# A change to a kernel

A Trainium2 kernel in raw Bass. Each change is traced through the code before it is run; then its result is given, and at the end why.

## The inputs

From the reference program:

~~~python
D_MODEL = 1024
BATCH = 1
SEQ = 256
DEPTH = 2
HEAD_DIM = 64
ATTN_WIDTH = D_MODEL // 2
N_Q_HEADS = ATTN_WIDTH // HEAD_DIM
N_KV_HEADS = 2
GQA_GROUP = N_Q_HEADS // N_KV_HEADS
KV_WIDTH = N_KV_HEADS * HEAD_DIM
WINDOW = 128
BLOCK = 128
N_BUCKETS = 32
MAX_DISTANCE = 128
SSM_GROUP_CH = 16
SSM_WIDTH = D_MODEL // 2
SSM_GROUPS = SSM_WIDTH // SSM_GROUP_CH
SSM_STATE = 64
DT_MIN = 1e-3
DT_MAX = 1e-1
N_BRANCHES = 2
IN_COLS = ATTN_WIDTH + 2 * KV_WIDTH + SSM_WIDTH + N_BRANCHES * D_MODEL
D_FF = 2816
N_EXPERTS = 8
TOP_K = 2
D_FF_EXPERT = 3584
N_DENSE = (DEPTH + 1) // 2
N_MOE = DEPTH // 2
PLE_DIM = 256
DEEPNORM_ALPHA = (2 * DEPTH) ** 0.25
DEEPNORM_BETA = (8 * DEPTH) ** -0.25
LN_EPS = 1e-5
NEG_INF = -1e30
kernel_name = "hybrid_swa_s5_moe_deepnorm"
~~~

The reference program's inputs, by name, type and shape:

~~~text
x: float32 [1, 256, 1024]
p: float32 [2, 1, 256, 256]
rel_bias: float32 [32, 8]
w_in: float32 [2, 1024, 3328]
attn_sinks: float32 [2, 8]
ssm_lambda_re: float32 [2, 32, 64]
ssm_lambda_im: float32 [2, 32, 64]
ssm_log_dt: float32 [2, 32]
ssm_b_re: float32 [2, 32, 64, 16]
ssm_b_im: float32 [2, 32, 64, 16]
ssm_c_re: float32 [2, 32, 16, 64]
ssm_c_im: float32 [2, 32, 16, 64]
ssm_d: float32 [2, 512]
w_glu: float32 [2, 512, 512]
b_glu: float32 [2, 512]
w_branch_attn: float32 [2, 512, 1024]
w_branch_ssm: float32 [2, 512, 1024]
w_out: float32 [2, 1024, 1024]
ln1_g: float32 [2, 1024]
ln1_b: float32 [2, 1024]
ffn_w_gate_up: float32 [1, 1024, 5632]
ffn_w_down: float32 [1, 2816, 1024]
moe_router: float32 [1, 1024, 8]
moe_w_gate_up: float32 [1, 8, 1024, 7168]
moe_w_down: float32 [1, 8, 3584, 1024]
ple_w_proj: float32 [2, 256, 1024]
ple_w_gate: float32 [2, 1024, 1024]
ln2_g: float32 [2, 1024]
ln2_b: float32 [2, 1024]
~~~

## The kernel

This version passes the check below. Parts that the changes do not touch are left out, as marked.

~~~python
from contextlib import ExitStack
import numpy as np
import concourse.bass as bass
from concourse import mybir
F32 = mybir.dt.float32
F32R = mybir.dt.float32r
I32 = mybir.dt.int32
U32 = mybir.dt.uint32
ALU = mybir.AluOpType
ACT = mybir.ActivationFunctionType
AX = mybir.AxisListType.X
P = 128
D = 1024
SEQ = 256
DEPTH = 2
KD = D // P
NB = SEQ // P
HEADS, HD, BUCKETS = 8, 64, 32
AW = 512
KA = AW // P
SG, SCH, SST = 32, 16, 64
CL = 4
NC = SEQ // CL
ST = SG * SST // P
DFF, DFE, NE, PLE = 2816, 3584, 8, 256
ALPHA = (2 * DEPTH) ** 0.25
EPS = 1e-5
NEG = -1e30
UNIT = 2048
RING = 6
SPLIT = 3
# ... lines 32 to 38 stand in the diff
DENSE_UNITS = 27
FFN_UNITS = 3 * FSTEPS
EXPERT_UNITS = 6 * ESTEPS
MOE_BASE = 2 * DENSE_UNITS + FFN_UNITS
LAYER_UNITS = DENSE_UNITS + FFN_UNITS
GEMM_GROUPS = 24
UNIT_OF_GROUP = {0: 0, 1: 1, 2: 2, 3: 3, 4: 4, 6: 5, 7: 6, 8: 7, 9: 8, 10: 9, 11: 10, 12: 11, 14: 12, 15: 13, 19: 15, 23: 17}
PLACE_IN_FULL = {5: 1, 13: 2, 16: 3, 17: 4, 18: 5, 20: 6, 21: 7, 22: 8}
# ... lines 47 to 53 stand in the diff
BIAS_W = 3 * P
def constants():
    import math
    c = np.zeros((P, 4 * P + 8), np.float32)
    c[:, 0:P] = np.eye(P)
    c[:, P:2 * P] = np.arange(P)[None, :]
    c[:, 2 * P:3 * P] = np.arange(P)[:, None] < np.arange(P)[None, :]
    c[:, 3 * P:4 * P] = 1.0
    c[:, 4 * P:] = np.arange(8)[None, :]
    hot = np.zeros((BUCKETS + 1, BIAS_W), np.float32)
    for m in range(BIAS_W):
        dist = 2 * P - 1 - m
        if not 0 <= dist < P:
            hot[BUCKETS, m] = NEG
            continue
        half = BUCKETS // 2
        large = half + int(np.float32(np.log(np.float32(max(dist, 1)) / np.float32(half)))
                           / np.float32(math.log(128 / half)) * np.float32(BUCKETS - half))
        hot[dist if dist < half else min(large, BUCKETS - 1), m] = 1.0
    return c, hot
def program(nc, x, xT_in, pT_in, relb, hot_in, const_in, sinks, lre_in, lim_in, ldt_in, bc_in,
            d_in, bglu_in, w_in, w_glu, w_ba, w_bs, w_out, ln_in, w_gu, w_dn, router, moe_gu, moe_dn,
            w_pp, w_pg, bias_scratch, out):
    ctx = ExitStack()
    with ctx:
        BASE, END = 16512, 229344
        top = [0]
        def place(name, shape, dt=F32, at=None):
            n = int(np.prod(shape[1:]))
            if at is None:
                at = top[0]
                top[0] += -(-n // 8) * 8
                assert BASE + 4 * top[0] <= END, (name, top[0])
            return nc.alloc_sbuf_tensor_at(name, shape, dt, offset=BASE + 4 * at)
        def sem(name):
# ... lines 89 to 94 stand in the diff
        lnp = place("lnp", [P, 2, D])
        cst = place("cst", [P, 4 * P + 8])
        small = place("small", [P, 48, 32])
        pT = place("pT", [P, 2, SEQ])
        xT_at = top[0]
        xT = place("xT", [P, KD, SEQ])
        rth, rtl = place("rth", [P, KD, 8], F32R), place("rtl", [P, KD, 8], F32R)
        npass = place("npass", [1, 8], I32)
        posm = place("posm", [P, NB, 2 * NE])
        comb = place("comb", [P, NB, 2 * NE])
        bias = place("bias", [P, HEADS, SEQ])
        arena_at = top[0]
        ARENA = (END - BASE) // 4 - arena_at
        arena = place("arena", [P, ARENA // 8 * 8])
        GIN_AT, PROD_AT, CPOW_AT, SHIFTED_AT, TURNS_AT, RAW_AT = 7936, 12544, 16640, 20736, 24832, 26880
# ... lines 110 to 115 stand in the diff
        gsh, gsl = (place(n, [P, 4, SEQ], F32R, at=arena_at + CPOW_AT + UNIT + i * 4 * SEQ) for i, n in enumerate(("gsh", "gsl")))
        aTh, aTl = (place(n, [P, 4, SEQ], F32R, at=arena_at + GIN_AT + i * 4 * SEQ) for i, n in enumerate(("aTh", "aTl")))
        mTh, mTl = (place(n, [P, KD, SEQ], F32R, at=arena_at + SHIFTED_AT + i * KD * SEQ) for i, n in enumerate(("mTh", "mTl")))
        over = [arena_at]
        def overlay(name, shape, dt=F32):
            t = place(name, shape, dt, at=over[0])
            over[0] += int(np.prod(shape[1:]))
            assert BASE + 4 * over[0] <= END, name
            return t
        xTl = overlay("xTl", [P, KD, SEQ], F32R)
        wh = overlay("wh", [P, SPLIT, UNIT], F32R)
        wl = place("wl", [P, SPLIT, UNIT], F32R, at=arena_at + PROD_AT)
        hidh_at = over[0]
        hidh = overlay("hidh", [P, 2, 512], F32R)
        hidl = overlay("hidl", [P, 2, 512], F32R)
        pTh = place("pTh", [P, 2, SEQ], F32R, at=hidh_at)
        pTl = place("pTl", [P, 2, SEQ], F32R, at=arena_at + RAW_AT)
        pth_at = over[0]
        hth = overlay("hth", [P, 2, 512])
        hga = overlay("hga", [P, 512])
        hff = overlay("hff", [P, 512])
        pth = place("pth", [P, 4, 512], at=pth_at)
# ... lines 138 to 140 left out
        xgh = overlay("xgh", [P, KD, P], F32R)
        xgl = overlay("xgl", [P, KD, P], F32R)
# ... lines 143 to 149 left out
        rt = pT[:, 0, 0:KD * 8].rearrange("p (a b) -> p a b", a=KD)
# ... lines 151 to 153 left out
        at = [0]
        def cut(n, *dims, reset=None):
            if reset is not None:
                at[0] = reset
            v = arena[:, at[0]:at[0] + n]
            at[0] += n
# ... lines 160 to 169 left out
        pr_at = at[0]
        pr = cut(8 * P, 8)
        gin_at = at[0]
        assert gin_at == GIN_AT
        gin = cut(ST * 2 * P, ST, 2)
        local_at = at[0]
        local = cut(ST * 32, ST)
        prod_at = at[0]
# ... lines 178 to 180 left out
        assert at[0] == CPOW_AT
        cpow = cut(2 * ST * CL * 32, 2).rearrange("p r (a t c) -> p r a t c", a=ST, t=CL)
        assert at[0] == SHIFTED_AT
        shifted = cut(ST * SEQ, ST)
        assert at[0] == TURNS_AT
        turns = cut(2 * ST * NC, 2, ST)
        assert at[0] == RAW_AT
        raw = cut(4 * ST * SCH, 4, ST)
        assert at[0] <= ARENA // 8 * 8
# ... lines 190 to 199 left out
        assert at[0] <= 16 * SEQ and BIAS_W <= ST * 32
# ... lines 201 to 206 left out
        sm_d, sm_hb = sm(32, 8), sm(33, 8)
        sink = sm(34, 16)
        stat = small[:, 35, 0:12].rearrange("p (a b) -> p a b", a=2)
        mv, veps, rstd, half_neg = sm(35, 2, 12), sm(35, 1, 14), sm(35, 1, 15), sm(35, 1, 16)
        mx, esk, den, neg_mx = (sm(37, 8, 8 * i) for i in range(4))
        lgt = small[:, 38, 0:16].rearrange("p (a b) -> p a b", a=2)
        top = small[:, 38, 16:32].rearrange("p (a b) -> p a b", a=2)
        selm = small[:, 39, 0:16].rearrange("p (a b) -> p a b", a=2)
        oh = small[:, 33, 8:24].rearrange("p (a b) -> p a b", a=2)
        topf = small[:, 32, 8:24].rearrange("p (a b) -> p a b", a=2)
        gts = sm(35, 6, 20)
        cnt = sm(36, 2, 12)
        psum = ctx.enter_context(nc.psum_tensor("psum", [P, 8, 512], F32))
        bank = [psum[:, i, :] for i in range(8)]
        def halves(b):
            return bank[b][:, :].rearrange("p (a b) -> p a b", a=2)
        OUT_BANKS = (2, 3, 5, 6)
        MAP_BANKS = ((4, 5, 6, 7), (0, 1, 4, 7))
        HIDDEN_BANKS = ((0, 1), (4, 7))
# ... lines 226 to 231 stand in the diff
        hi_ready, lo_ready = sem("unit_hi_ready"), sem("unit_lo_ready")
        xT_hi, xT_lo, pT_hi, pT_lo = sem("xT_hi_ready"), sem("xT_lo_ready"), sem("pT_hi_ready"), sem("pT_lo_ready")
        rt_hi, rt_lo = sem("router_hi_ready"), sem("router_lo_ready")
        hid_full, hid_hi, hT_lo, xg_lo = sem("hidden_product_ready"), sem("hidden_hi_ready"), sem("hiddenT_lo_ready"), sem("gathered_lo_ready")
        prep_in, const_dma, x_dma, bias_dma = sem("prep_landed"), sem("const_landed"), sem("x_landed"), sem("bias_moved")
        angle_dma, table_dma, xT_dma = sem("state_parameters_landed"), sem("bias_tables_landed"), sem("transposed_input_landed")
        powers_ready, bias_banks = sem("powers_ready"), (7, 6, 5, 4)
        lg8 = lg.rearrange("p a (b n) -> p (a b) n", n=P)
        bias_ps, bias_row, bias_out = sem("bias_row_ready"), sem("bias_row_copied"), sem("bias_row_stored")
        pt_dma, ln_dma, rt_dma, out_dma = sem("ple_input_landed"), sem("ln_landed"), sem("router_landed"), sem("out_stored")
        dve_step, pool_step, final_step = sem("vector_step"), sem("pool_step"), sem("vector_final_step")
        exp_in, exp_out = sem("prep_for_scalar"), sem("prep_from_scalar")
        turns_used = sem("turns_used")
        params_ready, turns_ready, raw_dma, zeroed = sem("params_ready"), sem("turns_ready"), sem("state_maps_landed"), sem("zeroed")
        bpow_ready, cpow_ready = sem("input_powers_ready"), sem("output_powers_ready")
        gin_full, gin_ready = sem("input_maps_turned"), sem("input_maps_ready")
        local_full, local_ready, shifted_ready = sem("local_maps_full"), sem("local_maps_ready"), [sem("shifted_by_scalar"), sem("shifted_by_pool")]
        g_full = sem("gemm_group_full")
        g_free = [sem("gemm_bank0_free"), sem("gemm_bank1_free")]
        u_ready, bu_full, bu_free = sem("u_ready"), sem("bu_full"), sem("bu_free")
# ... lines 252 to 270 left out
        block = ctx.enter_context(nc.Block())
        def of_layer(u):
            return (0, u) if u < LAYER_UNITS else (1, u - LAYER_UNITS)
        def ring_slot(u):
            i = of_layer(u)[1]
            return i % MIXER_RING if i < MIXER_UNITS else RING_ORDER[(i - MIXER_UNITS) % RING]
        landing, lands = {}, [0] * RING
        for u in range(MOE_BASE + NE * EXPERT_UNITS):
            lands[ring_slot(u)] += 1
            landing[u] = lands[ring_slot(u)]
        last_in = {ring_slot(u): u for u in range(LAYER_UNITS)}
        def arrived(eng, u, laps=0):
            eng.wait_ge(landed[ring_slot(u)], 16 * landing[u] + laps * 16)
        FIRST = (("g", 0), ("u", 0), ("g", 1))
        STEPS = (("u", 1), ("d", 0)) + tuple(x for j in range(2, ESTEPS) for x in (("g", j), ("u", j), ("d", j - 1)))
        AHEAD = (("g", 0), ("u", 0), ("d", ESTEPS - 1), ("g", 1))
        EXPERT_BASE = MOE_BASE + 2 * len(FIRST)
        order = {x: EXPERT_BASE + 2 * n for n, x in enumerate(STEPS)}
        order_ahead = {x: EXPERT_BASE + 2 * (len(STEPS) + n) for n, x in enumerate(AHEAD)}
        order_first = {x: MOE_BASE + 2 * n for n, x in enumerate(FIRST)}
# ... lines 291 to 299 stand in the diff
            l, i = of_layer(u)
            if MIXER_RING <= i < MIXER_UNITS:
                split_used(eng, u - MIXER_RING)
            elif i < MIXER_RING and l:
                split_used(eng, last_in[i])
            elif i in FREED_BY:
                split_used(eng, l * LAYER_UNITS + FREED_BY[i])
            elif i >= MIXER_UNITS:
                if l:
                    eng.wait_ge(lo_ready, split_index(u - RING) + 1)
                else:
                    split_used(eng, u - RING)
        def parts(u):
            l, i = of_layer(u)
            if i < MIXER_UNITS:
                return hi_place[HI_PLACE[l][i]], ringr[:, ring_slot(u), :]
            return wh[:, u % SPLIT, :], wl[:, u % SPLIT, :] if l else ringr[:, ring_slot(u), :]
        def hi_free(eng, u, laps):
            l, i = of_layer(u)
            if i >= MIXER_UNITS:
                if i >= MIXER_UNITS + SPLIT:
                    split_used(eng, u - SPLIT, laps * RING)
                return
            where = HI_PLACE[l][i]
            before = [j for j in HI_PLACE[l] if j < i and HI_PLACE[l][j] == where]
            if before:
                split_used(eng, l * LAYER_UNITS + max(before))
            elif where == "late":
# ... lines 328 to 335 stand in the diff
            arrived(eng, u, laps)
            hi_free(eng, u, laps)
            eng.activation(parts(u)[0], ring[:, ring_slot(u), :], ACT.Copy).then_inc(hi_ready, 1)
        def make_lo(eng, u, laps=0):
            eng.wait_ge(hi_ready, split_index(u) + 1 + laps * RING)
            hi, lo = parts(u)
            eng.tensor_tensor(lo, ring[:, ring_slot(u), :], hi.bitcast(F32), ALU.subtract).then_inc(lo_ready, 1)
        def group_full(eng, l, g):
            if g in UNIT_OF_GROUP:
                split_used(eng, l * LAYER_UNITS + UNIT_OF_GROUP[g])
            else:
                eng.wait_ge(g_full, 8 * l + PLACE_IN_FULL[g])
        class Chain:
            def __init__(self, eng, s):
                self.eng, self.sem, self.n, self.base = eng, s, 0, 0
            def link(self, ins):
                ins.then_inc(self.sem, 1)
                self.n += 1
                self.eng.wait_ge(self.sem, self.base + self.n)
        def make_turns(eng, link, temps, l):
# ... lines 356 to 358 left out
            for j in range(6):
                k = 1 << j
                n = min(ST, 256 // k)
                for a in range(0, ST, n):
# ... lines 363 to 371 left out
                    eng.tensor_tensor(c_out, c_out, t1, ALU.subtract)
# ... lines 373 to 378 left out
        def input_powers(eng, link, l, temps, n):
# ... lines 380 to 383 left out
            for a in range(0, ST, n):
# ... lines 385 to 387 left out
                for ri, (f1, f2, op) in enumerate(((lr, li, ALU.subtract), (li, lr, ALU.add))):
# ... lines 389 to 393 left out
        def output_maps(eng, link, l, temps):
# ... lines 395 to 401 left out
            eng.tensor_tensor(raw[:, 0], t[0], t[1], ALU.subtract)
# ... lines 403 to 408 left out
        def output_powers(eng, link, l, temps, n, starts):
            for a in starts:
# ... lines 411 to 413 left out
                for ri, (f1, f2, op) in enumerate(((li, lr, ALU.add), (lr, li, ALU.subtract))):
# ... lines 415 to 420 left out
        def shift_inputs(copy, g, quarters, done):
            src = uT.rearrange("p c (m t) -> p c m t", t=CL)
            dst = shifted.rearrange("p (c q) (m t) -> p c q m t", q=4, t=CL)
            for q in quarters:
                for k in range(CL):
                    ins = copy(dst[32 * k:32 * k + 32, 2 * g:2 * g + 2, q, :, k:CL], src[32 * q:32 * q + 32, 2 * g:2 * g + 2, :, 0:CL - k])
            ins.then_inc(done, 1)
        def dense_units(l):
# ... lines 429 to 438 left out
            yield from (krows(w_out[l], k) for k in range(0, KD, 2))
            yield krows(w_pp[l], 0)
            yield from (krows(w_pg[l], k) for k in range(0, KD, 2))
        @block.sync
        def _(sp):
            for row, src in ((LDT, ldt_in), (LIM, lim_in), (LRE, lre_in)):
                sp.dma_start(small[:, row, :], src).then_inc(angle_dma, 16)
            sp.dma_start(xT[:], xT_in.rearrange("(k p) n -> p k n", p=P)).then_inc(xT_dma, 16)
            def load(u, src, slot):
                if not isinstance(u, int):
                    if in_moe[0]:
                        sp.wait_ge(lo_ready, u - RING + 1 - PLAIN_UNITS)
# ... lines 451 to 457 left out
            def small_loads():
                sp.dma_start(raw.rearrange("p a b c -> p (a b c)"), bc_in[0]).then_inc(raw_dma, 16)
                sp.dma_start(cst[:], const_in[:, :]).then_inc(const_dma, 16)
                for dst, src in ((sm_d, d_in), (sm_hb, bglu_in), (sink, sinks)):
                    sp.dma_start(dst, src).then_inc(prep_in, 16)
            def skew_bias():
                sp.wait_ge(bias_row, HEADS)
                sp.dma_start(bias_scratch[:, 0:P, :].rearrange("h q m -> q h m"), rows).then_inc(bias_out, 16)
                sp.wait_ge(bias_out, 16)
                flat = bias_scratch.rearrange("h q m -> h (q m)")[:, P - 1:P - 1 + P * (BIAS_W - 1)]
                sp.dma_start(bias[:], flat.rearrange("h (q m) -> q h m", m=BIAS_W - 1)[:, :, 0:SEQ]).then_inc(bias_dma, 16)
            u = 0
            for l in range(DEPTH):
                for src in dense_units(l):
                    load(u, src, ring_slot(u))
                    u += 1
                    if u == 1:
                        sp.dma_start(relb_sb[0:BUCKETS + 1], relb).then_inc(table_dma, 16)
                        sp.dma_start(hot_sb[0:BUCKETS + 1], hot_in).then_inc(table_dma, 16)
                    if u == 2:
# ... lines 478 to 483 stand in the diff
                    dn = w_dn.rearrange("(k p) n -> p k n", p=P)
                    def hidden(u, i, first):
                        load(u, gu[:, :, bass.ds(i * 256, 256)], ring_slot(first))
                        load(u + 1, gu[:, :, bass.ds(DFF + i * 256, 256)], ring_slot(first + 1))
                    def down(u, i, first):
                        load(u, dn[:, bass.ds(i * 2, 2), :], ring_slot(first))
                    hidden(u, 0, u)
                    split_used(sp, MIXER_UNITS)
                    sp.dma_start(raw.rearrange("p a b c -> p (a b c)"), bc_in[1]).then_inc(raw_dma, 16)
                    hidden(u + 2, 1, u + 2)
                    down(u + 4, 0, u + 4)
                    hidden(u + 5, 2, u + 5)
                    down(u + 7, 1, u + 7)
                    u += 8
                    with sp.Fori(1, FSTEPS // 2) as m:
                        v = u + (m - 1) * 6
                        hidden(v, 2 * m + 1, u)
                        down(v + 2, 2 * m, u + 2)
                        hidden(v + 3, 2 * m + 2, u + 3)
# ... lines 503 to 510 left out
            def expert_units(kind, j, e, u, shift=0):
                for n in range(2):
                    if kind == "d":
                        src = dn[:, bass.ds(e * (DFE // P) + j * 4 + 2 * n, 2), :]
                    else:
                        c = j * 512 + (DFE if kind == "u" else 0)
                        src = gu[:, bass.ds(e * KD + 4 * n, 4), c:c + 512]
                    load(u + n + shift, src, ring_slot(u + n))
            for (kind, j), u in order_first.items():
# ... lines 520 to 522 left out
            with sp.Fori(0, more) as it:
                e, after, shift = it % NE, (it + 1) % NE, it * EXPERT_UNITS
                for (kind, j), u in order.items():
                    expert_units(kind, j, e, u, shift)
                for (kind, j), u in order_ahead.items():
                    expert_units(kind, j, e if kind == "d" else after, u, shift)
            for (kind, j), u in order_last.items():
# ... lines 530 to 535 left out
        def _(pe):
# ... lines 537 to 540 left out
            def product(dst, ah, al, u, rows, k, c, n, first, last):
                bh, bl = weights(u, rows, k, c, n)
                pe.matmul(dst, ah, bh, start=first, stop=False, skip_group_check=True)
                pe.matmul(dst, ah, bl, start=False, stop=False, skip_group_check=True)
                return pe.matmul(dst, al, bh, start=False, stop=last, skip_group_check=True)
            def product_by_column(dst, bh, bl, u, rows, k, c, first, last):
                ah, al = weights(u, rows, k, c, P)
                pe.matmul(dst, ah, bh, start=first, stop=False, skip_group_check=True)
                pe.matmul(dst, ah, bl, start=False, stop=False, skip_group_check=True)
                return pe.matmul(dst, al, bh, start=False, stop=last, skip_group_check=True)
# ... lines 551 to 585 left out
                                           start=(ri == 0), stop=(ri == 1), skip_group_check=True)
                mm.then_inc(local_full, 1)
            def turn_local(l):
                pe.wait_ge(local_ready, 2 * l + 1)
                for c in range(4):
                    mm = pe.transpose(bank[7][:, c * P:(c + 1) * P], ltmp[:, c * P:(c + 1) * P], ident)
                mm.then_inc(local_full, 1)
            def gather_half(ps, half):
                for k in range(4):
                    for b in range(NB):
                        dc = 4 * half + k
                        mm = pe.matmul(ps[:, k * P:(k + 1) * P], xb[:, b, dc * P:(dc + 1) * P], pick[:, b, :],
                                       start=(b == 0), stop=(b == NB - 1))
                mm.then_inc(x_full, 1)
            pe.wait_ge(xT_dma, 16)
            for l in range(DEPTH):
                U, G = l * LAYER_UNITS, l * GEMM_GROUPS
                state = {"u": U, "g": G}
                if l:
                    pe.wait_ge(xI_lo, 4)
# ... lines 606 to 612 stand in the diff
                        w = slot(u, KD)
                    b = open_group(g)
# ... lines 615 to 622 stand in the diff
                    state["u"], state["g"] = u + 1, g + 1
                def turn_values():
                    b = open_group(state["g"])
                    pe.wait_ge(const_dma, 16)
                    pe.wait_ge(v_ready, l + 1)
                    for t in range(NB):
                        mm = pe.transpose(b[:, t * P:(t + 1) * P], vt[:, t, :], ident)
                    mm.then_inc(g_full, 1)
                    state["g"] += 1
                def input_states(b):
                    n = 2 * l + b
                    pe.wait_ge(gin_ready, 8 * (l + 1))
                    for s in shifted_ready:
                        pe.wait_ge(s, n + 1)
                    if b:
                        pe.wait_ge(bu_free, n)
                    for i in range(8):
                        u4 = shifted[:, 8 * b + i].rearrange("p (m t) -> p m t", t=CL)
                        for ri in range(2):
# ... lines 642 to 664 left out
                def scores(r):
# ... lines 666 to 670 left out
                    for j, h in enumerate(hs):
                        q = HD * (h % 2)
                        if n == 0:
                            dst = bank[5 + j % 2][:, (j // 2) * P:(j // 2 + 1) * P]
                        else:
                            dst = halves(5 + j % 2)[:, j // 2, :]
                        mm = pe.matmul(dst, qT[q:q + HD, h // 2, n * P:(n + 1) * P], kT[q:q + HD, h // 4, 0:(n + 1) * P],
# ... lines 678 to 734 left out
                for m in range(4):
                    if m % 2 == 0:
                        b = open_group(g + m // 2)
                    for k in range(KA):
                        mm = product_by_column(b[:, (m % 2) * SEQ:(m % 2 + 1) * SEQ], gsh[:, k, :], gsl[:, k, :], u, KA, k, m * P,
# ... lines 740 to 746 left out
                def branch(b, c, n):
# ... lines 748 to 751 left out
                    for k in range(KA):
                        mm = product_by_column(b[:, n * SEQ:(n + 1) * SEQ], hi[:, k, :], lo[:, k, :], v, KA, k, (c % 4) * P,
# ... lines 754 to 767 left out
                for c in range(2, KD):
# ... lines 769 to 773 left out
                u, g = u + 4, g + KD
# ... lines 775 to 785 left out
                for i in range(4):
                    pe.wait_ge(lo_ready, split_index(u + i) + 1)
                    pe.wait_ge(m_lo, KD * l + 2 * i + 2)
# ... lines 789 to 811 left out
                if l == 1:
                    pe.wait_ge(rt_lo, 1)
                    pe.wait_ge(pp_read, 3)
                    dst = bank[0][0:NE, 0:SEQ]
                    for k in range(KD):
                        pe.matmul(dst, rth[:, k, :], xTh[:, k, :], start=(k == 0), stop=False)
                        pe.matmul(dst, rtl[:, k, :], xTh[:, k, :], start=False, stop=False)
                        mm = pe.matmul(dst, rth[:, k, :], xTl[:, k, :], start=False, stop=(k == KD - 1))
# ... lines 820 to 837 left out
                by_token_halves(u + 1, 4, OUT_BANKS, xTh, xTl, {1: turn_logits, 2: count_tokens, 3: first_gather})
                u += 5
                pe.wait_ge(pp_read, 2 * (l + 1))
                if l == 0:
                    def up(s, lap, par, free):
                        if free is not None:
                            pe.wait_ge(h_ready, free)
                        for o in range(2):
                            pe.wait_ge(lo_ready, split_index(s + o) + 1 + lap)
                            for f in range(2):
                                for k in range(KD):
                                    mm = product_by_column(bank[HIDDEN_BANKS[par][o]][:, f * SEQ:(f + 1) * SEQ], xTh[:, k, :], xTl[:, k, :],
                                                           s + o, KD, k, f * P, k == 0, k == KD - 1)
# ... lines 851 to 890 left out
            def project(j, o, u, it):
                for kk in (0, 4):
                    pe.wait_ge(lo_ready, split_index(u) + 1 + it * EXPERT_UNITS)
                    for k in range(4):
                        mm = product(bank[HIDDEN_BANKS[j % 2][o]], xgh[:, kk + k, :], xgl[:, kk + k, :], u, 4, k, 0, 512,
                                     kk + k == 0, kk + k == KD - 1)
# ... lines 897 to 943 left out
                pe.wait_ge(ye_ready, it + 1)
                pe.wait_ge(spread_ready, it + 1)
                for o in range(2):
                    pe.matmul(slot_group(x + 1 + o, it)[:, :], spread[:, 0, :], ye[:, o * 512:(o + 1) * 512],
                              start=True, stop=True).then_inc(x_full, 1)
                for o in range(2):
                    pe.matmul(bank[2 + o][:, :], spread[:, 1, :], ye[:, o * 512:(o + 1) * 512],
                              start=True, stop=True).then_inc(spread_full, 1)
            pe.wait_ge(xg_lo, 2)
            project(0, 0, order_first[("g", 0)], 0)
            project(0, 1, order_first[("u", 0)], 0)
            project(1, 0, order_first[("g", 1)], 0)
            pe.wait_ge(pass_ready, 1)
            more = pe.value_load(npass[0:1, 0:1], min_val=NE - 1, max_val=2 * NE - 1)
            with pe.Fori(0, more) as it:
                expert(it, False)
            expert(more, True)
        @block.scalar
        def _(act):
# ... lines 963 to 968 stand in the diff
                    act.wait_ge(bias_ps, h + 1)
                    act.activation(rows[:, h, :], bank[b][:, 0:BIAS_W], ACT.Copy).then_inc(bias_row, 1)
            def copy_maps(l):
                for n in range(8):
                    act.wait_ge(gin_full, 8 * l + n + 1)
                    dst = gin[:, 2 * n:2 * n + 2].rearrange("p a r n -> p (a r n)")
                    act.activation(dst, bank[MAP_BANKS[l][n % 4]][:, :], ACT.Copy).then_inc(gin_ready, 1)
            def copy_local(l, turn):
                act.wait_ge(local_full, 2 * l + turn + 1)
                act.activation(ltmp, bank[7][:, :], ACT.Copy).then_inc(local_ready, 1)
            for l in range(DEPTH):
                G = l * GEMM_GROUPS
                gate = [0]
                def group(g):
                    group_full(act, l, g)
                    return halves(g % 2)
                def early_hi(i):
                    if is_split(l, i):
                        make_hi(act, l * LAYER_UNITS + i)
# ... lines 988 to 1000 left out
                def copy_probs(r):
# ... lines 1002 to 1004 left out
                    for j in range(2):
                        ins = act.activation(pr[:, 4 * j:4 * j + 4, :], bank[5 + j][:, :].rearrange("p (a n) -> p a n", a=4), ACT.Copy)
                    ins.then_inc(pt_ready, 1)
                def copy_attended(r):
# ... lines 1009 to 1012 left out
                    act.activation(aTh[:, c:c + w, n * P:(n + 1) * P], src, ACT.Copy).then_inc(a_ready, 1)
                for g in (0, 1):
                    act.activation(uT[:, 2 * g:2 * g + 2, :], group(g), ACT.Copy).then_inc(u_ready, 1)
# ... lines 1016 to 1022 left out
                    shift_inputs(lambda d, s: act.activation(d, s, ACT.Copy), g, (0, 1), shifted_ready[0])
                for g in (2, 3):
                    src = group(g)
                    act.activation(qT[:, 2 * (g - 2):2 * (g - 1), :], src, ACT.Copy, scale=HD ** -0.5).then_inc(qk_ready, 1)
# ... lines 1027 to 1031 left out
                for kv in range(2):
                    for q in (0, HD):
                        ins = act.activation(kT[q:q + HD, kv, :], group(4)[kv * HD:(kv + 1) * HD, 0, :], ACT.Copy)
                ins.then_inc(qk_ready, 1)
                act.activation(vt.rearrange("p a b -> p (a b)"), group(4)[:, 1, :], ACT.Copy).then_inc(v_ready, 1)
# ... lines 1037 to 1042 left out
                act.activation(vt, bank[1][:, 0:2 * P].rearrange("p (a b) -> p a b", a=2), ACT.Copy).then_inc(qk_ready, 1)
                act.wait_ge(qk_ready, 4 * l + 4)
                act.nop().then_inc(g_free[1], 1)
                if l == 0:
                    act.wait_ge(bias_out, 16)
# ... lines 1048 to 1050 left out
                def gelu_hi(b):
                    act.wait_ge(gelu_ready, 2 * l + b + 1)
                    act.activation(gsh[:, 2 * b:2 * b + 2, :], ga[:, 2 * b:2 * b + 2, :], ACT.Copy, scale=0.5).then_inc(ga_hi, 1)
# ... lines 1054 to 1067 left out
                for b in range(2):
                    act.wait_ge(s_ready, 2 * l + b + 1)
                    act.activation(gsh[:, 2 * b:2 * b + 2, :], sT[:, 2 * b:2 * b + 2, :], ACT.Copy, scale=0.25).then_inc(s_hi, 1)
                early_hi(15), gates(), copy_probs(2), early_hi(16), copy_attended(2), early_hi(17)
                for k in range(KD):
                    act.wait_ge(m_ready, KD * l + k + 1)
                    act.activation(mTh[:, k, :], mtmp[:, k % 2, 2, :], ACT.Copy).then_inc(m_hi, 1)
# ... lines 1075 to 1079 left out
                U = l * LAYER_UNITS + MIXER_UNITS
                early_hi(21)
                act.wait_ge(pt_dma, 16 * (l + 1))
                act.activation(pTh[:], pT[:], ACT.Copy).then_inc(pT_hi, 1)
                make_hi(act, U), make_hi(act, U + 1)
                def turned(b):
                    for q in range(2):
                        act.wait_ge(t_full, 4 * l + 2 * b + q + 1)
                        src = bank[OUT_BANKS[2 * b + q]][:, :].rearrange("p (k n) -> p k n", k=4)
                        act.activation(xTh[:, 4 * q:4 * q + 4, b * P:(b + 1) * P], src, ACT.Copy).then_inc(xT_hi, 1)
                def copy_projection(b):
                    split_used(act, U)
                    act.wait_ge(ln_ready, 2 * NB * l + b + 1)
                    for o in range(2):
                        ins = act.activation(xa[:, b, o * 512:(o + 1) * 512], bank[(0, 1, 4, 7)[2 * b + o]][:, :], ACT.Copy, scale=0.5)
# ... lines 1095 to 1097 left out
                if l == 1:
                    act.wait_ge(rt_dma, 16)
                    act.activation(rth[:], rt, ACT.Copy).then_inc(rt_hi, 1)
# ... lines 1101 to 1109 left out
                if l == 1:
                    for half in range(2):
                        act.wait_ge(x_full, half + 1)
                        act.activation(xgh[:, 4 * half:4 * half + 4, :], bank[GATHER_BANKS[half]][:, :].rearrange("p (a b) -> p a b", a=4),
                                       ACT.Copy).then_inc(xg_ready, 1)
                make_hi(act, U + 6)
                split_used(act, U + 4)
# ... lines 1117 to 1122 left out
                if l == 0:
# ... lines 1124 to 1128 left out
                    def hidden_hi(i, par):
# ... lines 1130 to 1132 left out
                        act.activation(hidh[:, par, :], hff[:], ACT.Copy).then_inc(hid_hi, 1)
# ... lines 1134 to 1150 left out
                    make_hi(act, LAYER_UNITS), make_hi(act, LAYER_UNITS + 1)
                    copy_maps(1), copy_local(1, 0)
                    for i in range(4):
# ... lines 1154 to 1156 left out
                        act.activation(xTh[:, 4 * q:4 * q + 4, b * P:(b + 1) * P], src, ACT.Copy).then_inc(xI_hi, 1)
                    make_hi(act, LAYER_UNITS + 2)
# ... lines 1159 to 1161 left out
            def copy_gathered(x0, it):
                for half in range(2):
                    b = slot_group(x0 + half, it)
                    act.activation(xgh[:, 4 * half:4 * half + 4, :], b[:, :].rearrange("p (a b) -> p a b", a=4),
                                   ACT.Copy).then_inc(xg_ready, 1)
# ... lines 1167 to 1169 left out
            def hidden_tanh(j, it, unit, lap):
                split_used(act, unit + 1, lap)
                act.wait_ge(h_ready, FSTEPS + it * ESTEPS + max(j - 1, 0))
                act.activation(hth[:, j % 2, :], bank[HIDDEN_BANKS[j % 2][0]][:, :], ACT.Tanh, scale=0.5).then_inc(h_th, 1)
            def hidden_hi(i, x, it):
                act.activation(hidh[:, i % 2, :], slot_group(x, it)[:, :], ACT.Copy).then_inc(hT_ready, 1)
            def expert(it, last):
# ... lines 1177 to 1180 left out
                act.activation(spread[:], slot_group(1, it)[:, 0:2 * P].rearrange("p (a b) -> p a b", a=2),
                               ACT.Copy).then_inc(spread_ready, 1)
# ... lines 1183 to 1202 left out
                split_used(act, (order_last if last else order_ahead)[("d", ESTEPS - 1)] + 1, it * EXPERT_UNITS)
                act.activation(ye[:, 0:512], bank[2][:, :], ACT.Copy)
                act.activation(ye[:, 512:1024], bank[3][:, :], ACT.Copy).then_inc(ye_ready, 1)
# ... lines 1206 to 1216 left out
            expert(more, True)
        @block.gpsimd
        def _(pool):
            c = Chain(pool, pool_step)
            c.link(pool.memset(half_neg, -0.5))
            def load_ln(n):
                if n:
                    pool.wait_ge(ln_used, 2 * n)
                pool.dma_start(lnp[:], ln_in[n]).then_inc(ln_dma, 16)
            def zero(*views):
                for v in views:
                    ins = pool.memset(v, 0.0)
                ins.then_inc(zeroed, 1)
            def zero_maps(l):
                zero(bpow.rearrange("p r a k c -> p (r a k c)"))
                zero(cpow.rearrange("p r a t c -> p (r a t c)"), c0[l].rearrange("p r a c -> p (r a c)"))
            def root(n):
                for b in range(NB):
                    pool.wait_ge(var_ready, NB * n + b + 1)
# ... lines 1236 to 1241 stand in the diff
                for g in range(2):
                    pool.wait_ge(u_ready, 2 * l + g + 1)
                    if l:
                        pool.wait_ge(zeroed, 4)
                    shift_inputs(pool.tensor_copy, g, (2, 3), shifted_ready[1])
                split_used(pool, l * LAYER_UNITS + 17)
                load_ln(2 * l)
                pool.wait_ge(pT_lo, l + 1)
                if l == 0:
                    root(0)
                    load_ln(1)
                    split_used(pool, MIXER_UNITS)
                    zero(shifted.rearrange("p a n -> p (a n)"))
                    pool.dma_start(pT[:], pT_in[1].rearrange("(k p) n -> p k n", p=P)).then_inc(pt_dma, 16)
                    pool.wait_ge(res_ready, 1)
                    zero_maps(1)
                    pool.wait_ge(zeroed, 6)
                    pool.wait_ge(raw_dma, 32)
                    temps = [xb[:, 0, 256 * i:256 * i + 256] for i in range(4)]
# ... lines 1261 to 1275 left out
        def _(dve):
            c = Chain(dve, dve_step)
            link = c.link
            def exp_accurate(dst, src, t1, t2, t3):
# ... lines 1280 to 1290 left out
                link(dve.tensor_tensor(dst, t3, t1, ALU.mult))
# ... lines 1292 to 1306 left out
            for j in range(7):
# ... lines 1308 to 1311 left out
                dve.tensor_tensor(sm(PWR + j + 1), sm(K1), sm(K2), ALU.subtract)
# ... lines 1313 to 1326 left out
            dve.tensor_tensor(sm(LAR + 2), sm(LAR + 2), sm(NR), ALU.subtract)
# ... lines 1328 to 1345 left out
            link(dve.tensor_tensor(sm(CIM), sm(CIM), sm(K1), ALU.subtract))
# ... lines 1347 to 1349 left out
            def layer_norm(n, src, dst, b):
# ... lines 1351 to 1356 left out
                link(dve.scalar_tensor_tensor(out=dst[:, b, :], in0=src[:, b, :], scalar=mv[:, 0:1], in1=lnp[:, 0, :],
                                              op0=ALU.subtract, op1=ALU.mult))
                dve.wait_ge(rstd_ready, NB * n + b + 1)
                dve.scalar_tensor_tensor(out=dst[:, b, :], in0=dst[:, b, :], scalar=rstd, in1=lnp[:, 1, :],
# ... lines 1361 to 1378 left out
            def route():
# ... lines 1380 to 1383 left out
                for b in range(NB):
                    link(dve.max(top[:, b, :], lgt[:, b, :]))
                    link(dve.max_index(topi[:, b, :], top[:, b, :], lgt[:, b, :]))
                link(dve.tensor_copy(topf, topi[:]))
                dve.tensor_tensor(gts[:, 0:2], top[:, :, 1], top[:, :, 0], ALU.subtract).then_inc(soft_in, 1)
# ... lines 1389 to 1413 left out
            for l in range(DEPTH):
                G = l * GEMM_GROUPS
                def early_lo(i):
                    if is_split(l, i):
                        make_lo(dve, l * LAYER_UNITS + i)
# ... lines 1419 to 1424 left out
                def scan_states(b, between=None):
# ... lines 1426 to 1439 left out
                    link(dve.tensor_tensor(vw[:, 1, :], prod[:, 2, :], prod[:, 3, :], ALU.subtract))
# ... lines 1441 to 1452 left out
                    dve.tensor_tensor(xs[b][:, 0, :], prod[:, 0, :], prod[:, 1, :], ALU.subtract)
# ... lines 1454 to 1457 left out
                def logits(r):
# ... lines 1459 to 1473 left out
                    dve.tensor_tensor(esk[:, 0:w], sk, mx[:, 0:w], ALU.subtract).then_inc(soft_in, 1)
# ... lines 1475 to 1491 left out
                def attended_lo(r):
# ... lines 1493 to 1496 left out
                    dve.tensor_tensor(aTl[part], bank[7][:, 0:w * P].rearrange("p (c n) -> p c n", c=w), aTh[part].bitcast(F32),
                                      ALU.subtract).then_inc(a_lo, 1)
# ... lines 1499 to 1508 left out
                def gelu_lo(b):
                    dve.wait_ge(ga_hi, 2 * l + b + 1)
                    dve.scalar_tensor_tensor(out=gsl[:, 2 * b:2 * b + 2, :], in0=ga[:, 2 * b:2 * b + 2, :], scalar=0.5,
                                             in1=gsh[:, 2 * b:2 * b + 2, :].bitcast(F32), op0=ALU.mult, op1=ALU.subtract).then_inc(ga_lo, 1)
# ... lines 1513 to 1516 left out
                def gated_lo(b):
                    dve.wait_ge(s_hi, 2 * l + b + 1)
                    dve.scalar_tensor_tensor(out=gsl[:, 2 * b:2 * b + 2, :], in0=sT[:, 2 * b:2 * b + 2, :], scalar=0.25,
                                             in1=gsh[:, 2 * b:2 * b + 2, :].bitcast(F32), op0=ALU.mult, op1=ALU.subtract).then_inc(s_lo, 1)
# ... lines 1521 to 1538 left out
                def merged_lo(k):
                    dve.wait_ge(m_hi, KD * l + k + 1)
                    dve.tensor_tensor(mTl[:, k, :], mtmp[:, k % 2, 2, :], mTh[:, k, :].bitcast(F32), ALU.subtract).then_inc(m_lo, 1)
                for k in range(KD):
# ... lines 1543 to 1547 left out
                    link(dve.scalar_tensor_tensor(out=m[:, 1, :], in0=gth[:, KD + k, :], scalar=1.0, in1=a[:, SEQ:2 * SEQ],
# ... lines 1549 to 1557 left out
                merged_lo(KD - 1)
# ... lines 1559 to 1562 left out
                U = l * LAYER_UNITS + MIXER_UNITS
                dve.wait_ge(pT_hi, l + 1)
                dve.tensor_tensor(pTl[:], pT[:], pTh[:].bitcast(F32), ALU.subtract).then_inc(pT_lo, 1)
                split_used(dve, U - 3)
                make_lo(dve, U)
                for b in range(NB):
                    if b == 0:
                        dve.wait_ge(o_full, 2 * l + 1)
                    else:
                        split_used(dve, U - 1)
# ... lines 1573 to 1578 left out
                if l == 1:
                    dve.wait_ge(rt_hi, 1)
                    dve.tensor_tensor(rtl[:], rt, rth[:].bitcast(F32), ALU.subtract).then_inc(rt_lo, 1)
                for i in range(4):
# ... lines 1583 to 1585 left out
                    dve.tensor_tensor(xTl[part], bank[OUT_BANKS[i]][:, :].rearrange("p (k n) -> p k n", k=4), xTh[part].bitcast(F32),
                                      ALU.subtract).then_inc(xT_lo, 1)
# ... lines 1588 to 1591 left out
                else:
# ... lines 1593 to 1597 left out
                    for half in range(2):
                        dve.wait_ge(xg_ready, half + 1)
                        dve.tensor_tensor(xgl[:, 4 * half:4 * half + 4, :], bank[GATHER_BANKS[half]][:, :].rearrange("p (a b) -> p a b", a=4),
                                          xgh[:, 4 * half:4 * half + 4, :].bitcast(F32), ALU.subtract).then_inc(xg_lo, 1)
# ... lines 1602 to 1613 left out
                def hidden_lo(i, par):
                    dve.wait_ge(hid_hi, i)
                    dve.tensor_tensor(hidl[:, par, :], hff[:], hidh[:, par, :].bitcast(F32), ALU.subtract).then_inc(h_ready, 1)
                    dve.wait_ge(h_ready, i)
                if l == 0:
# ... lines 1619 to 1634 left out
                    make_lo(dve, LAYER_UNITS)
                    for b in range(NB):
                        if b == 0:
                            dve.wait_ge(o_full, 2)
                        else:
                            split_used(dve, LAYER_UNITS - 1)
# ... lines 1641 to 1644 left out
                    for i in range(4):
# ... lines 1646 to 1648 left out
                        dve.tensor_tensor(xIl[part], bank[OUT_BANKS[i]][:, :].rearrange("p (k n) -> p k n", k=4), xTh[part].bitcast(F32),
                                          ALU.subtract).then_inc(xI_lo, 1)
# ... lines 1651 to 1659 left out
            def gathered_lo(x0, n, it):
                for half in range(2):
                    dve.wait_ge(xg_ready, n + half + 1)
                    x = x0 + half
                    dve.tensor_tensor(xgl[:, 4 * half:4 * half + 4, :], bank[5 + x % 2][:, :].rearrange("p (a b) -> p a b", a=4),
                                      xgh[:, 4 * half:4 * half + 4, :].bitcast(F32), ALU.subtract).then_inc(xg_lo, 1)
# ... lines 1666 to 1673 left out
            def hidden_lo(i, x, it):
                dve.wait_ge(hT_ready, it * ESTEPS + i + 1)
                dve.tensor_tensor(hidl[:, i % 2, :], bank[5 + x % 2][:, :], hidh[:, i % 2, :].bitcast(F32),
                                  ALU.subtract).then_inc(hT_lo, 1)
# ... lines 1678 to 1733 left out
def kernel(**inputs):
    import concourse.bacc as bacc
    from concourse.bass_utils import run_bass_kernel_spmd
    a = {k: np.asarray(v) for k, v in inputs.items()}
# ... lines 1738 to 1747 left out
    arrays = {
        "x": a["x"].reshape(SEQ, D),
        "xT": np.ascontiguousarray(a["x"].reshape(SEQ, D).T),
# ... lines 1751 to 1765 left out
    for name, v in arrays.items():
# ... lines 1767 to 1773 left out
~~~

## The check

Each version is built for the chip and then run in the instruction-level simulator with its race detector on. The run must end, and the outputs must be finite and agree with the reference within bounds. A version can fail by a data race, a semaphore race, a deadlock, NaN or inf, wrong values, a read of memory that it has not written, or a refusal by the build. The simulator fills memory that was never written with NaN and refuses most reads of bytes that still belong to an earlier tile.

## Change 1, to the kernel above

~~~diff
--- before.py
+++ after.py
@@ -32,7 +32,7 @@
 FSTEPS = DFF // 256
 ESTEPS = DFE // 512
 MIXER_UNITS = 22
-PLAIN_UNITS = 13
+PLAIN_UNITS = 9
 MIXER_RING = 4
 RING_ORDER = (2, 3, 0, 5, 1, 4)
 FREED_BY = {22: 18, 23: 19, 24: 20, 25: 20, 26: 21, 27: 21}
@@ -47,7 +47,7 @@
 LATE_HI = {12: "ring4", 13: "ring5", 14: "late", 15: "ring4", 16: "ring5", 17: "norm", 18: "ring4", 19: "late", 20: "ring5", 21: "ring4"}
 EARLY_HI = {i: ("ring4", "ring5", "early")[i % 3] for i in range(11)} | {11: "turns"}
 ROUNDS = ((0, range(8)), (1, range(4)), (1, range(4, 8)))
-HI_PLACE = ({i: p for i, p in LATE_HI.items() if i != 13}, EARLY_HI | LATE_HI)
+HI_PLACE = ({i: p for i, p in (EARLY_HI | LATE_HI).items() if i >= PLAIN_UNITS}, EARLY_HI | LATE_HI)
 SLOT_GROUPS = 12
 EARLY = 2
 GELU_C = 0.7978845608028654
@@ -89,6 +89,7 @@
             return ctx.enter_context(nc.semaphore(name))
         ring = place("ring", [P, RING, UNIT])
         ringr = place("ring_split", [P, RING, UNIT], F32R, at=0)
+        xa_at = top[0]
         xa = place("xa", [P, NB, D])
         xb = place("xb", [P, NB, D])
         lnp_at = top[0]
@@ -110,6 +111,7 @@
         LATE_AT = SHIFTED_AT
         xTh = place("xTh", [P, KD, SEQ], F32R, at=xT_at)
         xIl = place("xIl", [P, KD, SEQ], F32R, at=lnp_at)
+        xIh = (place("x0h", [P, KD, SEQ], F32R, at=xa_at), xTh)
         hi_place = {"ring4": ringr[:, 4, :], "ring5": ringr[:, 5, :]}
         for name, where in (("early", arena_at + 8 * SEQ), ("late", arena_at + CPOW_AT), ("norm", lnp_at), ("turns", arena_at + TURNS_AT)):
             hi_place[name] = place("hi_" + name, [P, UNIT], F32R, at=where)[:]
@@ -226,6 +228,7 @@
         GATHER_BANKS = (4, 7)
         landed = [sem(f"unit_landed{i}") for i in range(RING)]
         unit_used = sem("unit_used")
+        x0_hi, x0_lo = sem("first_input_hi_ready"), sem("first_input_lo_ready")
         xI_hi, xI_lo, x_turned = sem("layer_input_hi_ready"), sem("layer_input_lo_ready"), sem("layer_input_turned")
         ga_hi, ga_lo, s_hi, s_lo = sem("gelu_hi_ready"), sem("gelu_lo_ready"), sem("s_hi_ready"), sem("s_lo_ready")
         a_lo, m_hi, m_lo, v_ready = sem("a_lo_ready"), sem("merged_hi_ready"), sem("merged_lo_ready"), sem("values_by_channel_ready")
@@ -291,9 +294,9 @@
         order_last = dict(order) | {("d", ESTEPS - 1): EXPERT_BASE + 2 * len(STEPS)}
         assert 2 * (len(STEPS) + len(AHEAD)) == EXPERT_UNITS
         def is_split(l, i):
-            return l == 1 or i == 12 or i >= 14
+            return l == 1 or i >= PLAIN_UNITS
         def split_index(u):
-            return u - PLAIN_UNITS if u >= 14 else 0
+            return u - PLAIN_UNITS
         def split_used(eng, u, laps=0):
             eng.wait_ge(unit_used, u + 1 + laps)
         def slot_free(eng, u):
@@ -328,8 +331,10 @@
                 eng.wait_ge(y_full, 2 * l + 2)
             elif where == "turns":
                 eng.wait_ge(xs_ready, 2 * l + 2)
-            elif l and where == "norm":
-                split_used(eng, LAYER_UNITS + 13)
+            elif where == "norm":
+                split_used(eng, l * LAYER_UNITS + 13)
+            elif not l and where == "early":
+                eng.wait_ge(bias_out, 16)
             elif l:
                 split_used(eng, last_in[int(where[4:])] if where != "early" else LAYER_UNITS - 1)
         def make_hi(eng, u, laps=0):
@@ -478,6 +483,7 @@
                         small_loads()
                     if u == RING:
                         skew_bias()
+                    if u == 18:
                         sp.dma_start(xa[:], x.rearrange("(b p) d -> p b d", p=P)).then_inc(x_dma, 16)
                 if l == 0:
                     gu = w_gu.rearrange("(k p) n -> p k n", p=P)
@@ -606,7 +612,10 @@
                     pe.wait_ge(gin_ready, 8 * (l + 1))
                 def project(kind):
                     u, g = state["u"], state["g"]
-                    if l:
+                    parted = is_split(*of_layer(u))
+                    if parted:
+                        if not l:
+                            pe.wait_ge(x0_lo, 1)
                         pe.wait_ge(lo_ready, split_index(u) + 1)
                     else:
                         arrived(pe, u)
@@ -615,8 +624,8 @@
                     for t in range(2):
                         dst = b[:, t * SEQ:(t + 1) * SEQ]
                         for k in range(KD):
-                            if l:
-                                mm = product_by_column(dst, xTh[:, k, :], xIl[:, k, :], u, KD, k, t * P, k == 0, k == KD - 1)
+                            if parted:
+                                mm = product_by_column(dst, xIh[l][:, k, :], xIl[:, k, :], u, KD, k, t * P, k == 0, k == KD - 1)
                             else:
                                 mm = pe.matmul(dst, w[:, k, t * P:(t + 1) * P], xT[:, k, :], start=(k == 0), stop=(k == KD - 1))
                     mm.then_inc(unit_used, 1)
@@ -963,6 +972,8 @@
             act.wait_ge(exp_in, 1)
             act.activation(sm(SN), sm(TH), ACT.Sin).then_inc(exp_out, 1)
             act.activation(sm(SH), sm(TH), ACT.Sin, scale=0.5).then_inc(exp_out, 1)
+            act.wait_ge(xT_dma, 16)
+            act.activation(xIh[0][:], xT[:], ACT.Copy).then_inc(x0_hi, 1)
             def copy_rows(turn):
                 for n, b in enumerate(bias_banks):
                     h = 4 * turn + n
@@ -1236,6 +1247,9 @@
                     pool.tensor_tensor(rstd, veps, half_neg, ALU.pow).then_inc(rstd_ready, 1)
             zero_maps(0)
             zero(shifted.rearrange("p a n -> p (a n)"))
+            pool.wait_ge(x0_hi, 1)
+            pool.tensor_tensor(xIl[:], xT[:], xIh[0][:].bitcast(F32), ALU.subtract).then_inc(x0_lo, 1)
+            pool.wait_ge(x0_lo, 1)
             pool.wait_ge(zeroed, 3)
             pool.dma_start(pT[:], pT_in[0].rearrange("(k p) n -> p k n", p=P)).then_inc(pt_dma, 16)
             for l in range(DEPTH):
~~~

### Trace

1. The diff, hunk by hunk.
 - `PLAIN_UNITS` goes from 13 to 9.
 - `HI_PLACE[0]` gains units 9, 10, 11 and 13.
 - `xIh[0]`, named `x0h`, is a float32r view over `xa`.
 - Semaphores `x0_hi` and `x0_lo` are new.
 - `is_split` and `split_index` lose their special cases for 12 and 13.
 - `hi_free` changes its "norm" wait and gains an "early" wait.
 - The load of `xa` moves from after `skew_bias` to `u == 18`.
 - `project` chooses the three-matmul path per unit.
 - Scalar writes `x0h`; Pool writes `xIl` over `lnp`.

2. Counting. Before, layer 0 split units 12, 14, 15, ... with indices 0, 1, 2. Now `u - PLAIN_UNITS` gives 9→0, 10→1, 11→2, 12→3, 13→4, 14→5, 21→12, and 22→13. There is no hole, so `eng.wait_ge(lo_ready, split_index(u) + 1)` for unit 9 asks for 1 and for unit 13 asks for 5. Layer 1's unit 60 has index 51, exactly the number of units 9 to 59. The symbolic load wait `u - RING + 1 - PLAIN_UNITS` shifts by the same constant. Are `early_hi(9)`, `early_hi(13)` and their low halves called in layer 0? Their call lines are partly left out, but the helper tests `if is_split(l, i)` itself and layer 1 needs every unit, so the printed form points to calls common to both layers.

3. High places in layer 0, by hand: 9 ring4, 10 ring5, 11 turns, 12 ring4, 13 ring5, 14 late, 15 ring4, 16 ring5, 17 norm. Unit 9 finds `before` empty and, with `l` zero, falls through with no wait. Is ring slot 4 idle? `ring_slot` gives `i % MIXER_RING`, slots 0 to 3, for the 22 mixer units; slots 4 and 5 are first loaded by FFN units 27 and 25, held by `FREED_BY` 21 and 20. Unit 20 is the last in ring5 and unit 21 the last in ring4, so both are covered. Unit 12 waits for `split_used(9)`, 13 for 10, 15 for 12 and 16 for 13. No place is overwritten while its former occupant is being read.

4. Unit 11 in "turns". `eng.wait_ge(xs_ready, 2 * l + 2)` asks for 2 in layer 0, both scans finished. The region is words 24832 to 26880; `mTl` ends at 24832 and `pTl` starts at 26880. The next writer would be layer 1's turns. Pool's visible layer-1 preparation follows `split_used(pool, MIXER_UNITS)`, which needs unit 22 used and therefore unit 11; the call that makes the turns is left out. "early" belongs to units 2, 5 and 8, which are plain in layer 0, so the new `bias_out` branch is not reached there.

5. `x0h` against the load of `xa`. Both are 2048 words per partition at `xa_at`. The DMA now follows `load(17)`. `slot_free` for 17 calls `split_used(eng, 13)`, a wait for `unit_used` at 14. Unit 13 is the last w_in unit (3328 columns in 256s are 13 units; glu stands at 12), so it is the last `project`. Its increment sits on its last matmul, and matmuls complete in program order by the Trainium skill's TensorE page. Pool's read of `x0h` also precedes it, through `pe.wait_ge(x0_lo, 1)`. The body of `load` is left out where it would call `slot_free`; otherwise the old ring would already be unsafe. In layer 1 `u` starts at 60, so the load occurs once.

6. `xIl` over `lnp`. Writers of `lnp` in order: Pool's subtraction, Scalar's unit-17 high half, `load_ln(0)`. Unit 17 now waits `split_used(eng, l * LAYER_UNITS + 13)`, so unit 13's reads are done; `load_ln` follows `split_used(17)`. Without the widened "norm" branch, unit 17 would have raced unit 13; the diff carries it.

7. First writes. Scalar waits `xT_dma` 16 before copying `xT` to `x0h`; Pool waits `x0_hi` before reading both, which also orders it after the `xT` landing. PE waits `x0_lo`, reached through `x0_hi`. `xT` is overwritten as `xTh` only after layer 0's output products. Every byte PE reads has a writer under that name.

8. Legality. `x0h` is [128, 8, 256] float32r written by an ACTIVATE copy, as `xTh` is. The Pool operands are all SBUF, so its lack of PSUM access does not matter, and the subtraction has DVE's form. PE's `xIh[l][:, k, :]` and `xIl[:, k, :]` are [128, 256]; `dst` is [128, 256], half a bank. Only the first matmul per destination starts it, with two destinations in sequence in one bank: t=0 ends before t=1 starts, so clearing the bits costs nothing. The arithmetic is high·high plus two cross terms, the same as layer 1, so accuracy holds.

9. Deadlock? `skew_bias` holds the sync queue after unit 5 until eight rows are copied. Could Scalar sit in `early_hi(9)`, which needs unit 9 landed, before copying rows? In layer 1 that call waits for unit 6, group 7, which needs bank 1 freed after group 5; that comes from `act.nop().then_inc(g_free[1], 1)`. So the call stands after the nop. Directly below it is `if l == 0: act.wait_ge(bias_out, 16)`, which cannot pass before the rows are copied. Rows therefore come first, and no cycle forms. Scalar's wait on `xT_dma` depends only on an early unconditional DMA. Pool's wait on `x0_hi` comes after its three zeroing increments, so nothing waiting on `zeroed` 3 is blocked.

10. Remaining question: does anything else use `xa` or `lnp` as scratch in the prologue? The layer-0 temporaries on Vector are in left-out lines. The old `xa` load was issued early with no visible wait on Vector, which speaks against `xa`. For `lnp`, whose first write used to be late, the printed lines do not settle it; the printed layer-1 temporaries lie in `xb`. Likewise, no printed line waits on `x_dma`; the consumer of `xa` is the residual, later than unit 13.

11. Weighing. No printed line shows a fault. The riskiest access is the DMA into `xa` over `x0h`, closed by `split_used(eng, u - MIXER_RING)` for unit 17. Behind it is Pool's early write to `lnp`, closed against its printed users by the "norm" wait. The remaining doubt is unseen prologue scratch and the call order of the early halves. The forecast is that the version should pass.

Verdict before the run: it passes the check (chance of passing: 77 in 100).

### Result

The version passed the check.

## Why change 1 passed

A near version failed with a data race:

~~~text
RaceCondition: Serialization hazard (Pool instruction with Q7 core 4 reading SBUF partitions 64-79 then Pool instruction with Q7 core 0 reading SBUF partitions 64-79): the earlier instruction is Pool instruction #11 and engine Pool is only synchronized with Pool instructions through #9 when the current instruction issues; two Q7 cores both reading, or both writing, the same 16 SBUF partitions at the same time can corrupt data and hang the Pool engine (seen on trn2 hardware). Make the Pool engine wait for the earlier instruction's completion before it issues the current one.
Earlier instruction:
[cut]
~~~

From that version to this one:

~~~diff
--- before.py
+++ after.py
@@ -1250,4 +1250,5 @@
             pool.wait_ge(x0_hi, 1)
             pool.tensor_tensor(xIl[:], xT[:], xIh[0][:].bitcast(F32), ALU.subtract).then_inc(x0_lo, 1)
+            pool.wait_ge(x0_lo, 1)
             pool.wait_ge(zeroed, 3)
             pool.dma_start(pT[:], pT_in[0].rearrange("(k p) n -> p k n", p=P)).then_inc(pt_dma, 16)
~~~

The case rests on the message's rule: two Q7 cores must not both read the same 16 SBUF partitions at once, and Pool cores count from the operand's start partition. The skill page on GPSIMD adds that consecutive Pool instructions are no barrier between cores.

The new subtraction reads `xT[:]` and `xIh[0][:]` from partition 0, so core 4 reads partitions 64-79. The next Pool compute in the code is `shift_inputs(pool.tensor_copy, g, (2, 3), shifted_ready[1])`. Its first source is `src[32 * q:32 * q + 32, ...]` with `q` = 2, starting at partition 64, so core 0 reads partitions 64-79.

The only line that differs is `pool.wait_ge(x0_lo, 1)`, which holds Pool until the subtraction completes. Without it, `zeroed` 3 covers only the memsets, and `u_ready` comes from plain units that need no `x0_lo`. The near run reports core 4 and then core 0 on 64-79, with instruction #11 uncovered. The printed part of the message names neither instruction. Memsets read no SBUF, so #11 is the subtraction, the only Pool compute instruction before that copy that reads SBUF; the copy is the first Pool read to start at partition 64.

The version with the wait passed in the simulator. A chip run was not run.

The trace in hindsight. The pass was forecast without reaching its most fragile point. Steps 8 and 9 treat the Pool subtraction's operands and its `x0_hi` wait, but no step compares it with the next Pool copies or quotes Pool's own wait on `x0_lo`.

Step 3 is false in "FFN units 27 and 25". `DENSE_UNITS = 27`, so unit 25 is dense and only 27 is FFN; its slots and `FREED_BY` values recount correctly.

Step 6 is false in "Without the widened "norm" branch, unit 17 would have raced unit 13". Scalar runs `early_hi(16)` before `early_hi(17)`, and unit 16 shares "ring5" with unit 13, so `hi_free` for 16 already waits `split_used` of 13; the widened branch repeats a wait that Scalar has passed.

Step 2 (calls of the early halves), step 5 (body of `load`), step 9 (place of the row copies) and step 10 (scratch users) rested on left-out lines. The pass settles those doubts for the simulator.

To carry over. When a change adds a Pool instruction, compare its partitions with those of every Pool compute instruction, before or after it, that no covering wait or drain on Pool separates from it, counting Q7 cores from each operand's start.
